# A change to a kernel

A Trainium2 kernel in Tile. Each change is traced through the code before it is run; then its result is given, and at the end why.

## The inputs

From the reference program:

~~~python
D_MODEL = 2048
BATCH = 1
SEQ = 512
DEPTH = 2
MIX_WIDTH = 2048
CONV_WIDTH = 1024
CONV_KERNEL = 31
MOBA_HEADS = 8
MOBA_HEAD_DIM = 128
MOBA_WIDTH = MOBA_HEADS * MOBA_HEAD_DIM
MOBA_BLOCK = 256
MOBA_TOPK = 3
MOBA_QCHUNK = 32
EVEN_IN = 3 * CONV_WIDTH + 4 * MOBA_WIDTH
DSA_HEADS = 16
DSA_HEAD_DIM = 128
DSA_WIDTH = DSA_HEADS * DSA_HEAD_DIM
Q_LORA = 512
KV_LORA = 256
IDX_HEADS = 16
IDX_DIM = 64
DSA_TOPK_MAX = 256
DSA_QCHUNK = 128
ODD_IN = Q_LORA + KV_LORA + IDX_DIM + IDX_HEADS + DSA_WIDTH
N_EVEN = (DEPTH + 1) // 2
N_ODD = DEPTH // 2
EPS = 1e-6
kernel_name = 'hybrid_conformer_moba_dsa_block'
_drawn_inputs = setup_inputs
def setup_inputs(seed: int = 0) -> dict:
    key = jax.random.key(seed)
    ks = jax.random.split(key, 24)
    f32 = jnp.float32
    out_mult = (2.0 * DEPTH) ** -0.5
    def w(k, shape, fan_in, mult=1.0):
        return jax.random.normal(k, shape, f32) * (mult * fan_in ** -0.5)
    def gain(k, shape):
        return 1.0 + 0.02 * jax.random.normal(k, shape, f32)
    def bias(k, shape):
        return 0.02 * jax.random.normal(k, shape, f32)
    return {
        'x': jax.random.normal(ks[0], (BATCH, SEQ, D_MODEL), f32),
        'even_norm': gain(ks[1], (N_EVEN, D_MODEL)),
        'even_w_in': w(ks[2], (N_EVEN, D_MODEL, EVEN_IN), D_MODEL),
        'even_b_glu': bias(ks[3], (N_EVEN, 2 * CONV_WIDTH)),
        'even_w_dw': w(ks[4], (N_EVEN, CONV_KERNEL, CONV_WIDTH), CONV_KERNEL),
        'even_b_dw': bias(ks[5], (N_EVEN, CONV_WIDTH)),
        'even_conv_ln_g': gain(ks[6], (N_EVEN, CONV_WIDTH)),
        'even_conv_ln_b': bias(ks[7], (N_EVEN, CONV_WIDTH)),
        'even_w_pw': w(ks[8], (N_EVEN, CONV_WIDTH, CONV_WIDTH), CONV_WIDTH),
        'even_b_pw': bias(ks[9], (N_EVEN, CONV_WIDTH)),
        'even_w_out': w(ks[10], (N_EVEN, MIX_WIDTH, D_MODEL), MIX_WIDTH, out_mult),
        'odd_norm': gain(ks[11], (N_ODD, D_MODEL)),
        'odd_w_in': w(ks[12], (N_ODD, D_MODEL, ODD_IN), D_MODEL),
        'odd_q_norm': gain(ks[13], (N_ODD, Q_LORA)),
        'odd_w_qb': w(ks[14], (N_ODD, Q_LORA, DSA_WIDTH), Q_LORA),
        'odd_kv_norm': gain(ks[15], (N_ODD, KV_LORA)),
        'odd_w_uk': w(ks[16], (N_ODD, DSA_HEADS, DSA_HEAD_DIM, KV_LORA), DSA_HEAD_DIM),
        'odd_w_uv': w(ks[17], (N_ODD, DSA_HEADS, KV_LORA, DSA_HEAD_DIM), KV_LORA),
        'odd_w_iq': w(ks[18], (N_ODD, Q_LORA, IDX_HEADS * IDX_DIM), Q_LORA),
        'odd_ik_ln_g': gain(ks[19], (N_ODD, IDX_DIM)),
        'odd_ik_ln_b': bias(ks[20], (N_ODD, IDX_DIM)),
        'odd_w_out': w(ks[21], (N_ODD, DSA_WIDTH, D_MODEL), DSA_WIDTH, out_mult),
        'final_norm': gain(ks[22], (D_MODEL,)),
    }
def setup_inputs(seed=0):
    import zlib
    import numpy as np
    out = dict(_drawn_inputs(seed))
    spreads = {}
    factors = {'even_norm': 8.0,
     'even_b_glu': 8.0,
     'even_b_dw': 8.0,
     'even_conv_ln_g': 8.0,
     'even_conv_ln_b': 8.0,
     'even_b_pw': 8.0,
     'odd_norm': 6.607,
     'odd_q_norm': 8.0,
     'odd_kv_norm': 8.0,
     'odd_ik_ln_g': 8.0,
     'odd_ik_ln_b': 8.0,
     'final_norm': 2.824}
    for name, (base, spread) in spreads.items():
        noise = np.random.default_rng([zlib.crc32(name.encode()), seed]).standard_normal(out[name].shape)
        drawn = base * np.exp(spread * noise) if base else spread * noise
        out[name] = jnp.asarray(drawn.astype(out[name].dtype))
    for name, factor in factors.items():
        out[name] = (out[name] * factor).astype(out[name].dtype)
    return out
~~~

## The kernel

This version passes the check below. Parts that the changes do not touch are left out, as marked.

~~~python
from contextlib import ExitStack
import concourse.bass as bass
import concourse.tile as tile
from concourse import mybir
F32 = mybir.dt.float32
F32R = mybir.dt.float32r
I32 = mybir.dt.int32
AF = mybir.ActivationFunctionType
OP = mybir.AluOpType
PSUM = bass.MemoryType.PSUM
DRAM = bass.MemoryType.DRAM
P = 128
T = 512
NT = T // P
DM = 2048
KC = DM // P
CW = 1024
NCW = CW // P
TAPS = 31
HE = 8
HO = 16
# ... lines 22 to 30 stand in the diff
BIG = 3.0e38
OUT = -3.4e38
CUT = -3.3e38
def f32(ap):
    return ap.bitcast(F32)
class Builder:
    def __init__(self, tc, ctx, d, out):
        self.tc = tc
        self.nc = tc.nc
        self.d = d
        self.out = out
        self.t = 30.0
        p = lambda name, **k: ctx.enter_context(tc.tile_pool(name=name, bufs=1, **k))
        self.sb = p("sb")
        self.ps = p("ps", space=PSUM)
        self.dr = p("dr", space=DRAM)
        self.n = 0
        self.marks = []
    def at(self, t):
        self.tc.cur_priority = int(1000 * max(t, 1.0))
# ... lines 51 to 57 stand in the diff
    def psum(self, tag):
        return self.ps.tile([P, 512], F32, tag="ps" + tag, name=self.name("ps" + tag), bufs=self.PB[tag])
    def const(self, name, shape, dt=F32):
        return self.sb.tile(list(shape), dt, tag="k_" + name, name=name, bufs=1)
    def mm3(self, ps, lh, ll, rh, rl, start, stop, first=False):
        mm = self.nc.tensor.matmul
        if first:
            mm(ps, lh, rh, start=start, stop=False)
            mm(ps, lh, rl, start=False, stop=False)
            return mm(ps, ll, rh, start=False, stop=stop)
        i = mm(ps, lh, rl, start=start, stop=False)
        mm(ps, ll, rh, start=False, stop=False)
        mm(ps, lh, rh, start=False, stop=stop)
        return i
    def split(self, src, th, tl, scale=None):
        nc = self.nc
        if scale is None:
            i = nc.scalar.activation(th, src, AF.Copy)
            nc.vector.tensor_tensor(tl, src, f32(th), op=OP.subtract)
        else:
# ... lines 78 to 120 stand in the diff
                for i, (wh, wl) in enumerate(w):
                    ws = slice((k - k0) * P, (k - k0 + 1) * P)
                    self.mm3(ps[i], wh[:, ws], wl[:, ws], xh, xl, k == 0, k == KC - 1, first=k < 4)
        self.t = t0 + 22
        return ps
    def colsum(self, src, rows=P, m=P):
        ps = self.psum("o")
        self.nc.tensor.matmul(ps[:m, :], self.ones[:rows, :m], src, start=True, stop=True)
        return ps[:m, :]
    def inv_rms(self, dst, sq, n, rows=P, t=None, cs=range(NT), gap=1.0):
        nc = self.nc
        at = (lambda o: None) if t is None else (lambda o: self.at(t + gap * o))
        at(0)
        sq = sq if isinstance(sq, list) else [sq]
        m = len(cs)
        ps = self.psum("o")
        for i, c in enumerate(cs):
            for j, a in enumerate(sq):
# ... lines 139 to 162 stand in the diff
        for c in range(NT):
            w = P * (c + 1)
            self.at(ts(c))
            ps = self.psum("s")
            cs = slice(c * P, (c + 1) * P)
            self.mm3(ps[:, :w], q[0][:, cs], q[1][:, cs], k[0][:, :w], k[1][:, :w], True, True)
            p = self.s(ptag)
            mn, sm = self.s("col", (P, 1)), self.s("col", (P, 1))
            nc.vector.tensor_tensor_reduce(out=p[:, :w], in0=ps[:, :w], in1=bias(c), scale=1.0, scalar=-OUT,
                                           op0=OP.add, op1=OP.min, accum_out=mn)
            nc.scalar.activation(p[:, :w], p[:, :w], AF.Exp, bias=mn, scale=-1.0, accum_out=sm)
            nc.vector.reciprocal(sm, sm)
            nc.vector.tensor_scalar(p[:, :w], p[:, :w], sm, None, op0=OP.mult)
            self.at(tt(c))
            if c == 0:
                px = [self.psum("x") for _ in range(3)]
            for j in range(c + 1):
                b, o = BLOCK[j]
                o += (c - j) * P
                nc.tensor.transpose(px[b][:, o:o + P], p[:, j * P:(j + 1) * P], self.ident)
        parts = []
        for b in (0, 1):
            ph, pl = self.s("pt", dt=F32R), self.s("pt", dt=F32R)
            self.split(px[b], ph, pl)
            parts.append((ph, pl))
        hl = self.s("pt", dt=F32R)
        self.split(px[2][:, :256], hl[:, :256], hl[:, 256:])
        parts.append((hl[:, :256], hl[:, 256:]))
        self.at(tv)
        po = self.psum("o")
        for j in range(NT):
            b, o = BLOCK[j]
            vh, vl = v(j)
            n = T - j * P
            self.mm3(po[:, j * P:], vh, vl, parts[b][0][:, o:o + n], parts[b][1][:, o:o + n], j == 0, j == NT - 1)
        return po
    def setup(self):
# ... lines 200 to 205 left out
        ps = self.psum("o")
# ... lines 207 to 210 left out
        self.ident = self.const("ident", (P, P))
        nc.vector.tensor_scalar(self.ident, jp, 0.0, None, op0=OP.is_equal)
# ... lines 213 to 220 left out
        self.at(0.5)
        nc.scalar.dma_start(self.xg, d["xg"])
        self.at(30)
        nc.sync.dma_start(self.cst, d["cst"])
        self.r = self.const("r", (P, T))
    def c(self, key, i=0, rows=P):
        o = COLS[key] + i
        return self.cst[:rows, o:o + 1]
    def load_x(self):
        nc, d = self.nc, self.d
        self.xs = []
        raw = []
# ... lines 233 to 242 stand in the diff
        with self.tc.issue_after(last):
            for k in range(KC):
                self.at(38 + 0.6 * k)
                sq = acc if k == 0 else self.s("tmp")
                nc.scalar.activation(sq, raw[k], AF.Square)
                if k:
                    nc.vector.tensor_tensor(acc, acc, sq, op=OP.add)
        self.inv_rms(self.r, acc, DM, t=54)
        self.at(self.t)
    def conv_in(self):
# ... lines 253 to 255 left out
        for n in range(NCW):
            if n == 0:
                pg, pv = self.gemm_pair(d["w_in"][NCW], d["w_in"][0])
                self.at(self.t)
            else:
                pg = self.gemm(d["w_in"][NCW + n], self.xs, tag="x" if n == 1 else "g")
            sg = self.s("tmp")
            nc.vector.tensor_tensor(sg, pg, self.r, op=OP.mult)
            nc.scalar.activation(sg, sg, AF.Sigmoid, bias=self.c("b_glu", NCW + n))
            if n:
                pv = self.gemm(d["w_in"][n], self.xs)
            va = self.s("tmp")
            nc.vector.tensor_tensor(va, pv, self.r, op=OP.mult)
            u = self.s("u", (P, TAPS - 1 + T))
# ... lines 270 to 280 stand in the diff
                    nc.vector.tensor_scalar(y, u[:, :T], self.c("w_dw", n * TAPS), self.c("b_dw", n),
                                            op0=OP.mult, op1=OP.add)
                else:
                    nc.vector.scalar_tensor_tensor(y, u[:, i:i + T], self.c("w_dw", n * TAPS + i), y,
                                                   op0=OP.mult, op1=OP.add)
            self.cy.append(y)
    def conv_norm(self, t):
        nc = self.nc
        def step():
            nonlocal t
            t += 1.8
            self.at(t)
        acc = self.s("row")
# ... lines 294 to 299 left out
        nc.scalar.activation(mu, self.colsum(acc), AF.Copy, scale=1.0 / CW)
# ... lines 301 to 304 left out
        acc = self.s("row")
        for n in range(NCW):
            step()
            sq = self.s("u") if n else acc
            nc.scalar.activation(sq, self.cy[n], AF.Square)
            if n:
                nc.vector.tensor_tensor(acc, acc, sq, op=OP.add)
        rs = self.s("row")
        t = self.inv_rms(rs, acc, CW, t=t + 4)
        for n in range(NCW):
            step()
            nc.vector.tensor_tensor(self.cy[n], self.cy[n], rs, op=OP.mult)
        t += 3
        for n in range(NCW):
            self.at(t + 0.1 * n)
            nc.scalar.activation(self.cy[n], self.cy[n], AF.Silu, scale=self.c("ln_g", n), bias=self.c("ln_b", n))
# ... lines 321 to 327 stand in the diff
            for w in range(3):
                ps = self.gemm(d["w_in"][(3 + w) * NCW + h], self.xs)
                z = self.s("tmp")
                if w == 0:
                    nc.vector.scalar_tensor_tensor(z, ps, -SCALE, self.r, op0=OP.mult, op1=OP.mult)
                else:
                    nc.vector.tensor_tensor(z, ps, self.r, op=OP.mult)
                if w == 2:
                    self.at(self.t + 2.5)
                    px = self.psum("x")
                    for j in range(NT):
                        nc.tensor.transpose(px[:, j * P:(j + 1) * P], z[:, j * P:(j + 1) * P], self.ident)
                    z = px
                zh, zl = self.s("T", dt=F32R), self.s("T", dt=F32R)
                self.split(z, zh, zl)
                parts.append((zh, zl))
            q, k, v = parts
            po = self.attention(q, k, lambda j: (v[0][:, j * P:(j + 1) * P], v[1][:, j * P:(j + 1) * P]),
                                lambda c: self.cmask[:, T - P * (c + 1):],
                                lambda c: th + 23 + 1.3 * c, lambda c: th + 32 + 1.3 * c, th + 42)
            ps = self.gemm(d["w_in"][6 * NCW + h], self.xs)
# ... lines 349 to 399 stand in the diff
        for i, z in enumerate(zs):
            if i == 0:
                nc.scalar.activation(acc, z, AF.Square)
            else:
                sq = self.s("u")
                nc.scalar.activation(sq, z, AF.Square)
                nc.vector.tensor_tensor(acc, acc, sq, op=OP.add)
        rs = self.s("row")
        self.inv_rms(rs, acc, n)
        parts = []
        for i, z in enumerate(zs):
            nc.vector.scalar_tensor_tensor(z, z, self.c(key, i), rs, op0=OP.mult, op1=OP.mult)
            zh, zl = self.s(tag, dt=F32R), self.s(tag, dt=F32R)
            self.split(z, zh, zl)
            parts.append((zh, zl))
        return parts
    def scaled(self, n, tag):
        ps = self.gemm(self.d["w_in2"][n], self.xs)
        z = self.s(tag)
        self.nc.vector.tensor_tensor(z, ps, self.r, op=OP.mult)
# ... lines 420 to 437 stand in the diff
        nc.scalar.activation(sq[:DI, :], ik[:DI, :], AF.Square)
        rs = self.s("row")
        self.inv_rms(rs, sq, DI, DI)
        nc.vector.scalar_tensor_tensor(ik[:DI, :], ik[:DI, :], self.c("ik_g", 0, DI), rs[:DI, :],
                                       op0=OP.mult, op1=OP.mult)
        nc.vector.tensor_scalar(ik[:DI, :], ik[:DI, :], self.c("ik_b", 0, DI), None, op0=OP.add)
        nc.sync.dma_start(ik[DI:, :], ik[:DI, :])
        lo, hi = slice(0, DI), slice(DI, P)
        ilh, ihl = self.s("T", dt=F32R), self.s("T", dt=F32R)
        nc.scalar.activation(ihl[lo, :], ik[lo, :], AF.Copy)
        nc.scalar.activation(ilh[hi, :], ik[hi, :], AF.Copy)
        nc.vector.tensor_tensor(ilh[lo, :], ik[lo, :], f32(ihl[lo, :]), op=OP.subtract)
        nc.vector.tensor_tensor(ihl[hi, :], ik[hi, :], f32(ilh[hi, :]), op=OP.subtract)
        h0, zh = self.s("T", dt=F32R), self.s("T", dt=F32R)
        nc.vector.memset(f32(h0[hi, :]), 0.0)
        nc.vector.memset(f32(zh[lo, :]), 0.0)
        nc.scalar.activation(h0[lo, :], ik[lo, :], AF.Copy)
        nc.scalar.activation(zh[hi, :], ik[hi, :], AF.Copy)
        gates = []
# ... lines 457 to 475 stand in the diff
                cross, main = (ilh, h0) if e == 0 else (ihl, zh)
                for c in range(1, NT):
                    w = P * (c + 1)
                    cs = slice(c * P - KTOP, (c + 1) * P - KTOP)
                    px = self.psum("s")
                    nc.tensor.matmul(px[:, :w], iq[:, cs], cross[:, :w], start=True, stop=False)
                    nc.tensor.matmul(px[:, :w], iq[:, cs], main[:, :w], start=False, stop=True)
                    rl = self.s("tmp")
                    nc.scalar.activation(rl[:, :w], px[:, :w], AF.Relu)
                    if h == 0:
                        nc.vector.tensor_scalar(sc[c][:, :w], rl[:, :w], iw[:, c, h:h + 1], None, op0=OP.mult)
# ... lines 487 to 497 left out
        for r in range(KTOP // 8):
            self.at(tk)
            tk += TKP
            m8 = [self.s("m8", (P, 8)) for _ in range(1, NT)]
            for c in range(1, NT):
                nc.vector.max(m8[c - 1], sc[c][:, :P * (c + 1)])
            for c in range(1, NT):
                a = sc[c][:, :P * (c + 1)]
                nc.vector.match_replace(out=a, in_to_replace=m8[c - 1], in_values=a, imm_value=OUT)
        for c in range(1, NT):
            a = sc[c][:, :P * (c + 1)]
            nc.vector.tensor_scalar(a, a, CUT, BIG, op0=OP.is_gt, op1=OP.mult)
        while len(gates) < HO:
            gate()
        def bias(c):
            return self.cmask[:, T - P:] if c == 0 else sc[c][:, :P * (c + 1)]
        self.ys = []
# ... lines 515 to 522 stand in the diff
                ps = self.psum("g")
                for a in range(2):
                    c = 2 * b + a
                    for k in range(2):
# ... lines 527 to 547 stand in the diff
                    else:
                        self.split(ps, zh, zl)
                    parts.append((zh, zl))
                k, q = parts
# ... lines 552 to 617 stand in the diff
def _columns():
# ... lines 619 to 625 stand in the diff
NCOLS = _columns()
def body(tc, d, out):
    with ExitStack() as ctx:
        b = Builder(tc, ctx, d, out)
        b.setup()
        b.load_x()
        b.even()
        b.odd()
        b.final()
    return b
def layout(inputs):
    import numpy as np
    I = {k: np.asarray(v) for k, v in inputs.items()}
    cont = np.ascontiguousarray
    def tiles(w):
# ... lines 641 to 651 stand in the diff
    a["w_iq"] = tiles(I["odd_w_iq"][0])
    qb = tiles(I["odd_w_qb"][0]).reshape(HO // 2, 2, P, 512).transpose(0, 2, 1, 3).reshape(HO // 2, P, 1024)
# ... lines 654 to 660 stand in the diff
    a["cst"] = cont(np.concatenate([
# ... lines 662 to 668 stand in the diff
    import numpy as np
# ... lines 670 to 681 stand in the diff
~~~

## The check

Each version is built for the chip and then run in the instruction-level simulator with its race detector on. The run must end, and the outputs must be finite and agree with the reference within bounds. A version can fail by a data race, a semaphore race, a deadlock, NaN or inf, wrong values, a read of memory that it has not written, or a refusal by the build. The simulator fills memory that was never written with NaN and refuses most reads of bytes that still belong to an earlier tile. Tile gives a tile its slot at its first write; tiles of one tag take their slots in the order in which the code first writes them, while other ready work may be reordered; a deadlock over slots is found when the kernel is built.

## Change 1, to the kernel above

~~~diff
--- before.py
+++ after.py
@@ -22,9 +22,10 @@
 HI = 16
 DI = 64
 KTOP = 128
+H = T // 2
 TKP = 4.0
 GI = 4
-PIECE = 512
+PIECE = 1024
 EPS = 1e-6
 SCALE = 128.0 ** -0.5
 IWS = 1.0 / 32.0
@@ -51,7 +52,7 @@
     def name(self, s):
         self.n += 1
         return f"{s}_{self.n}"
-    BUFS = dict(A1=16, A2=16, G=8, Y=16, T=8, C=8, tmp=4, p=2, wr=4, wh=3, wl=3, u=2, pt=8, row=2, col=24, m8=6)
+    BUFS = dict(Z=56, T=8, sc=3, tmp=4, p=2, W=11, u=2, pt=8, row=2, col=24, m8=6)
     def s(self, tag, shape=(P, T), dt=F32):
         return self.sb.tile(list(shape), dt, tag=tag, name=self.name(tag), bufs=self.BUFS[tag])
     PB = dict(g=2, s=2, x=3, o=1)
@@ -78,43 +79,145 @@
             i = nc.scalar.activation(th, src, AF.Copy, scale=scale)
             nc.vector.scalar_tensor_tensor(tl, src, scale, f32(th), op0=OP.mult, op1=OP.subtract)
         return getattr(i, "ins", i)
-    LEAD = 8.0
-    def weights(self, dram, t, tags=("wr", "wh", "wl"), queue=None):
-        n = dram.shape[-1]
+    LEAD = 10.0
+    def raw(self, dram, t):
         self.at(t - self.LEAD)
-        raw = self.s(tags[0], (P, PIECE))
-        wh = self.s(tags[1], (P, PIECE), F32R)
-        wl = self.s(tags[2], (P, PIECE), F32R)
-        (queue or self.nc.sync).dma_start(raw[:, :n], dram)
-        self.split(raw[:, :n], wh[:, :n], wl[:, :n])
+        w = self.s("W", (P, PIECE))[:, :dram.shape[-1]]
+        self.nc.sync.dma_start(w, dram)
+        return w
+    def parts(self, raw):
+        n = raw.shape[-1]
+        wh, wl = [self.s("W", (P, PIECE), F32R)[:, :n] for _ in range(2)]
+        self.split(raw, wh, wl)
         return wh, wl
-    STEP = 0.65
+    def weights(self, dram, t):
+        return self.parts(self.raw(dram, t))
+    STEP = 0.68
+    def gemms(self, drams, xs, tags, m=P, n=T, order=None):
+        nk = len(xs)
+        ps = [self.psum(tag) for tag in tags]
+        per = PIECE // P
+        t = self.t
+        for k0 in range(0, nk, per):
+            k1 = min(k0 + per, nk)
+            ks = [k for k in (order or range(nk)) if k0 <= k < k1]
+            for dram, p in zip(drams, ps):
+                wh, wl = self.weights(dram[:, k0 * m:k1 * m], t)
+                for k in ks:
+                    self.at(t)
+                    ws = slice((k - k0) * m, (k - k0 + 1) * m)
+                    xh, xl = xs[k]
+                    self.mm3(p[:m, :n], wh[:, ws], wl[:, ws], xh, xl, k0 == 0 and k == ks[0], k1 == nk and k == ks[-1])
+                    t += self.STEP
+        self.t = t
+        self.at(t)
+        return ps
     def gemm(self, dram, xs, m=P, tag="g", n=T):
-        nk = len(xs)
-        ps = self.psum(tag)
-        t0 = self.t
-        per = PIECE // P
-        cuts = list(range(0, nk, per)) + [nk]
-        for k0, k1 in zip(cuts, cuts[1:]):
-            nkk = k1 - k0
-            wh, wl = self.weights(dram[:, k0 * m:(k0 + nkk) * m], t0 + self.STEP * k0)
-            for k in range(nkk):
-                self.at(t0 + self.STEP * (k0 + k))
-                xh, xl = xs[k0 + k]
-                i = self.mm3(ps[:m, :n], wh[:, k * m:(k + 1) * m], wl[:, k * m:(k + 1) * m], xh, xl,
-                         k0 + k == 0, k0 + k == nk - 1)
-                if k0 + k == 0:
-                    self.marks.append((i.ins.name, t0))
-        self.t = t0 + self.STEP * nk
-        self.at(self.t)
-        return ps
+        return self.gemms([dram], xs, [tag], m, n)[0]
+    def op(self, src):
+        z = self.s("Z", dt=F32R)
+        self.split(src, z[:, :H], z[:, H:])
+        return z
+    def operands(self, b11, b12, b21, b22, plain=True):
+        nc = self.nc
+        ta, tb = self.s("p"), self.s("p")
+        t1, t2, t3, t4 = ta[:, :H], ta[:, H:], tb[:, :H], tb[:, H:]
+        nc.vector.tensor_tensor(t3, b22, b12, op=OP.subtract)
+        nc.vector.tensor_tensor(t1, b11, b12, op=OP.subtract)
+        nc.vector.scalar_tensor_tensor(t2, t1, -1.0, b22, op0=OP.mult, op1=OP.subtract)
+        nc.vector.scalar_tensor_tensor(t4, t2, -1.0, b21, op0=OP.mult, op1=OP.subtract)
+        o = dict(t3=self.op(t3))
+        if plain:
+            o["b11"] = self.op(b11)
+            o["b21"] = self.op(b21)
+        for key, src in (("t4", t4), ("t1", t1), ("t2", t2), ("b22", b22)):
+            o[key] = self.op(src)
+        return o
+    def unit(self, dw, ys, xt, tags):
+        nc = self.nc
+        td, tb = tags
+        t = self.t
+        Q = PIECE // T
+        KH = len(ys)
+        def piece(i, j, q):
+            return self.raw(dw[i][j][:, q * PIECE:(q + 1) * PIECE], t)
+        def product(ps, key, w, q):
+            nonlocal t
+            wh, wl = w
+            for kk in range(Q):
+                k = Q * q + kk
+                y = ys[k][key]
+                for m in range(2):
+                    self.at(t)
+                    ms = slice(m * P, (m + 1) * P)
+                    ml = slice(H + m * P, H + (m + 1) * P)
+                    ws = slice(kk * T, (kk + 1) * T)
+                    self.mm3(ps[m], y[:, ms], y[:, ml], wh[:, ws], wl[:, ws], k == 0 and key != "t2", k == KH - 1)
+                    t += self.STEP
+        def add(i, j, ps, op=OP.add):
+            for m in range(2):
+                x = xt[i][2 * j + m]
+                nc.vector.tensor_tensor(x, x, ps[m], op=op)
+        two = lambda tag: [self.psum(tag), self.psum(tag)]
+        D, A = two(td), two("g")
+        for q in range(KH // Q):
+            a11, a21 = piece(0, 0, q), piece(1, 0, q)
+            w1 = self.parts(a11)
+            nc.vector.tensor_tensor(a21, a21, a11, op=OP.add)
+            w3 = self.parts(a21)
+            product(A, "b11", w1, q)
+            product(D, "t3", w3, q)
+        self.at(t)
+        add(1, 1, D, OP.subtract)
+        add(0, 0, A)
+        B = two(tb)
+        for q in range(KH // Q):
+            product(B, "b21", self.parts(piece(0, 1, q)), q)
+        self.at(t)
+        add(0, 0, B)
+        D = two(td)
+        for q in range(KH // Q):
+            product(D, "t4", self.parts(piece(1, 1, q)), q)
+        self.at(t)
+        add(1, 0, D, OP.subtract)
+        E, F = two(tb), two(td)
+        for q in range(KH // Q):
+            a21, a22, a11, a12 = piece(1, 0, q), piece(1, 1, q), piece(0, 0, q), piece(0, 1, q)
+            nc.vector.tensor_tensor(a21, a21, a22, op=OP.add)
+            w1 = self.parts(a21)
+            nc.vector.tensor_tensor(a11, a11, a21, op=OP.add)
+            w2 = self.parts(a11)
+            nc.vector.tensor_tensor(a12, a12, a11, op=OP.add)
+            w4 = self.parts(a12)
+            product(E, "t1", w1, q)
+            product(A, "t2", w2, q)
+            product(F, "b22", w4, q)
+        self.t = t
+        self.at(t)
+        for m in range(2):
+            s = self.s("tmp")
+            nc.scalar.activation(s, E[m], AF.Copy)
+            nc.vector.tensor_tensor(s, s, A[m], op=OP.add)
+            for x, ps, op in ((xt[1][m], A[m], OP.subtract), (xt[1][2 + m], s, OP.subtract), (xt[0][2 + m], s, OP.add)):
+                nc.vector.tensor_tensor(x, x, ps, op=op)
+        for m in range(2):
+            x = xt[0][2 + m]
+            nc.vector.tensor_tensor(x, x, F[m], op=OP.add)
     def gemm_pair(self, da, db):
+        nc = self.nc
         ps = [self.psum("g"), self.psum("s")]
         t0 = self.t
         cuts = (0, 1, 4, 8, 12, 16)
         for k0, k1 in zip(cuts, cuts[1:]):
-            w = [self.weights(dram[:, k0 * P:k1 * P], t0 + 1.3 * k0 if k0 else 9.5, ("C", "T", "pt"),
-                              None if k0 else self.nc.scalar) for dram in (da, db)]
+            w = []
+            n = (k1 - k0) * P
+            for dram in (da, db):
+                self.at(t0 + 1.3 * k0 - 8 if k0 else 1.5)
+                raw = self.s("Z")[:, :n]
+                (nc.sync if k0 else nc.scalar).dma_start(raw, dram[:, k0 * P:k1 * P])
+                wh, wl = self.s("T", dt=F32R)[:, :n], self.s("pt", dt=F32R)[:, :n]
+                self.split(raw, wh, wl)
+                w.append((wh, wl))
             for k in range(k0, k1):
                 self.at(t0 + 1.3 * k)
                 xh, xl = self.xs[k]
@@ -139,24 +242,33 @@
                 nc.tensor.matmul(ps[:, i:i + 1], a[:rows, c * P:(c + 1) * P], self.ones[:rows, 0:1],
                                  start=j == 0, stop=j == len(sq) - 1)
         at(2)
-        v, y, r = [self.s("m8", (P, 8))[:, :m] for _ in range(3)]
-        nc.vector.tensor_scalar(v, ps[:, :m], 1.0 / n, EPS, op0=OP.mult, op1=OP.add)
+        r = self.root(ps[:, :m], n)
+        at(6)
+        ps = self.spread(r, at)
+        if dst is None:
+            return ps
+        nc.scalar.activation(dst, ps, AF.Copy)
+        return None if t is None else t + 11
+    def root(self, sq, n):
+        nc = self.nc
+        v, y, r = [self.s("m8", (P, 8))[:, :sq.shape[-1]] for _ in range(3)]
+        nc.vector.tensor_scalar(v, sq, 1.0 / n, EPS, op0=OP.mult, op1=OP.add)
         nc.scalar.activation(y, v, AF.Sqrt)
         nc.vector.reciprocal(y, y)
         nc.vector.tensor_tensor(r, y, y, op=OP.mult)
         nc.vector.scalar_tensor_tensor(r, r, -0.5, v, op0=OP.mult, op1=OP.mult)
         nc.vector.scalar_tensor_tensor(r, r, 1.5, y, op0=OP.add, op1=OP.mult)
+        return r
+    def spread(self, r, at=lambda o: None):
+        nc = self.nc
+        m = r.shape[-1]
         dg = self.s("u")
-        at(6)
         for i in range(m):
             nc.vector.tensor_scalar(dg[:, i * P:(i + 1) * P], self.ident, r[:, i:i + 1], None, op0=OP.mult)
         at(9)
         ps = self.psum("o")
         nc.tensor.matmul(ps[:, :m * P], self.ones, dg[:, :m * P], start=True, stop=True)
-        if dst is None:
-            return ps
-        nc.scalar.activation(dst, ps, AF.Copy)
-        return None if t is None else t + 11
+        return ps
     def attention(self, q, k, v, bias, ts, tt, tv, ptag="p"):
         nc = self.nc
         px = []
@@ -233,10 +345,9 @@
         acc = self.s("row")
         for k in range(KC):
             self.at(12 + 1.3 * k if k else 1)
-            x = self.s("Y")
+            x = self.s("Z")
             nc.sync.dma_start(x, d["xT"][:, k, :])
-            tag = "A1" if k < 8 else "A2"
-            xh, xl = self.s(tag, dt=F32R), self.s(tag, dt=F32R)
+            xh, xl = self.s("Z", dt=F32R), self.s("Z", dt=F32R)
             last = self.split(x, xh, xl, self.xg[:, k:k + 1])
             self.xs.append((xh, xl))
             raw.append(x)
@@ -270,11 +381,11 @@
             nc.vector.memset(u[:, :TAPS - 1], 0.0)
             nc.vector.scalar_tensor_tensor(u[:, TAPS - 1:], va, self.c("b_glu", n), sg, op0=OP.add, op1=OP.mult)
             pa = self.gemm(d["w_in"][2 * NCW + n], self.xs, tag="x" if n == 0 else "g")
-            g = self.s("G")
+            g = self.s("Z")
             nc.vector.tensor_tensor(g, pa, self.r, op=OP.mult)
             nc.scalar.activation(g, g, AF.Silu)
             self.ag.append(g)
-            y = self.s("C")
+            y = self.s("Z")
             for i in range(TAPS):
                 self.at(self.t + 10 + 1.6 * i)
                 if i == 0:
@@ -321,7 +432,7 @@
     def even(self):
         nc, d = self.nc, self.d
         self.conv_in()
-        self.ys = [None] * KC
+        ybs = []
         for h in range(HE):
             th = self.t
             parts = []
@@ -349,51 +460,72 @@
             g = self.s("T")
             nc.vector.tensor_tensor(g, ps, self.r, op=OP.mult)
             nc.scalar.activation(g, g, AF.Silu)
-            y = self.s("tmp")
+            y = self.s("Z")
             nc.vector.tensor_tensor(y, po, g, op=OP.mult)
-            yh, yl = self.s("Y", dt=F32R), self.s("Y", dt=F32R)
-            self.split(y, yh, yl)
-            self.ys[NCW + h] = (yh, yl)
+            ybs.append(y)
             self.t += 5.3
             if h == 1:
                 self.conv_norm(self.t)
         self.at(self.t - 5)
         cs = []
         for n in range(NCW):
-            ch, cl = self.s("A1" if n < 4 else "A2", dt=F32R), self.s("A1" if n < 4 else "A2", dt=F32R)
+            ch, cl = self.s("T", dt=F32R), self.s("pt", dt=F32R)
             self.split(self.cy[n], ch, cl)
             cs.append((ch, cl))
+        ys = []
         for n in range(NCW):
             ps = self.gemm(d["w_pw"][n], cs)
             y = self.s("tmp")
             nc.vector.scalar_tensor_tensor(y, ps, self.c("b_pw", n), self.ag[n], op0=OP.add, op1=OP.mult)
-            yh, yl = self.s("G", dt=F32R), self.s("T", dt=F32R)
-            self.split(y, yh, yl)
-            self.ys[n] = (yh, yl)
-        ys = self.ys[NCW:] + self.ys[:NCW]
-        self.x1 = []
-        self.xs = []
-        acc = self.s("row")
-        for n in range(KC):
-            self.at(self.t - 10)
-            x = self.s("tmp")
-            nc.sync.dma_start(x, d["xT"][:, n, :])
-            ps = self.gemm(d["w_out"][n], ys)
-            nc.vector.tensor_tensor(x, x, ps, op=OP.add)
-            tag = "A1" if n < 8 else "A2"
-            xh, xl = self.s(tag, dt=F32R), self.s(tag, dt=F32R)
-            self.split(x, xh, xl, self.c("odd_norm", n))
-            self.xs.append((xh, xl))
-            keep = self.dr.tile([P, T], F32, tag=f"x1_{n}", name=f"x1_{n}", bufs=1)
-            nc.sync.dma_start(keep, x)
-            self.x1.append(keep)
-            if n == 0:
-                nc.scalar.activation(acc, x, AF.Square)
-            else:
-                sq = self.s("u")
-                nc.scalar.activation(sq, x, AF.Square)
-                nc.vector.tensor_tensor(acc, acc, sq, op=OP.add)
-        self.inv_rms(self.r, acc, DM)
+            ys.append(self.operands(ybs[n][:, :H], ybs[n][:, H:], y[:, :H], y[:, H:]))
+        self.x1 = {}
+        self.xs = [None] * KC
+        self.order = [*range(8), *range(12, 16), *range(8, 12)]
+        sums = self.s("col", (P, 16))
+        pre = []
+        for u in range(2):
+            xt = self.tokens(u, lambda c, i: d["x"][c * P:(c + 1) * P, i * T:(i + 1) * T], ("T", "pt")[u])
+            self.unit(d["w_out"][u], ys, xt, ("sx", "xs")[u])
+            t = self.t
+            for i in (1, 0):
+                for c in range(NT):
+                    x = xt[i][c]
+                    self.at(t + (2 if u else 8))
+                    j = 2 * u + i
+                    keep = self.dr.tile([P, T], F32, tag=f"x1_{c}_{j}", name=f"x1_{c}_{j}", bufs=1)
+                    nc.sync.dma_start(keep, x)
+                    self.x1[c, j] = keep
+                    sq = self.s("u")
+                    nc.scalar.activation(sq, x, AF.Square, accum_out=sums[:, 4 * j + c:4 * j + c + 1])
+                for f in range(4):
+                    n = 8 * u + 4 * i + f
+                    self.at(t + (2 + f if u else 24 + 4 * i + f))
+                    px = self.psum("o")
+                    for c in range(NT):
+                        nc.tensor.transpose(px[:, c * P:(c + 1) * P], xt[i][c][:, f * P:(f + 1) * P], self.ident)
+                    xh, xl = self.s("Z", dt=F32R), self.s("Z", dt=F32R)
+                    self.split(px, xh, xl, self.c("odd_norm", n))
+                    self.xs[n] = (xh, xl)
+        self.at(self.t + 6)
+        v = self.total(sums)
+        nc.scalar.activation(self.r, self.spread(self.root(v, DM)), AF.Copy)
+        self.at(self.t)
+    def tokens(self, u, dram, tag):
+        xt = []
+        self.at(self.t - 8)
+        for i in range(2):
+            xt.append([])
+            for c in range(NT):
+                x = self.s(tag)
+                self.nc.sync.dma_start(x, dram(c, 2 * u + i))
+                xt[i].append(x)
+        return xt
+    def total(self, sums):
+        nc = self.nc
+        v = self.s("m8", (P, 8))
+        nc.vector.tensor_tensor(v, sums[:, :8], sums[:, 8:], op=OP.add)
+        nc.vector.tensor_tensor(v[:, :4], v[:, :4], v[:, 4:], op=OP.add)
+        return v[:, :4]
     def normed(self, zs, n, key, tag):
         nc = self.nc
         acc = self.s("row")
@@ -420,18 +552,24 @@
         return z
     def odd(self):
         nc, d = self.nc, self.d
-        cq = self.normed([self.scaled(n, "C") for n in range(4)], 512, "q_norm", "G")
-        ckv = self.normed([self.scaled(4 + n, "C") for n in range(2)], 256, "kv_norm", "T")
+        zq = []
+        for ps in self.gemms([d["w_in2"][n] for n in range(3)], self.xs, "ggs", order=self.order):
+            z = self.s("pt")
+            nc.vector.tensor_tensor(z, ps, self.r, op=OP.mult)
+            zq.append(z)
+        zq.append(self.scaled(3, "pt"))
+        cq = self.normed([z for z in zq], 512, "q_norm", "Z")
+        ckv = self.normed([self.scaled(4 + n, "pt") for n in range(2)], 256, "kv_norm", "T")
         m = DI + HI
         ps = self.gemm(d["w_ikw"], self.xs, m=m)
-        z = self.s("C")
+        z = self.s("sc")
         nc.vector.tensor_tensor(z[:m, :], ps[:m, :], self.r[:m, :], op=OP.mult)
         iw = self.const("iw", (P, NT, HI))
         px = self.psum("x")
         for c in range(NT):
             nc.tensor.transpose(px[:, c * P:c * P + m], z[:m, c * P:(c + 1) * P], self.ident[:m, :m])
             nc.vector.tensor_scalar(iw[:, c, :], px[:, c * P + DI:c * P + m], IWS, None, op0=OP.mult)
-        ik = self.s("C")
+        ik = self.s("sc")
         mu = self.colsum(z[:DI, :], DI, DI)
         nc.vector.scalar_tensor_tensor(ik[:DI, :], mu, -1.0 / DI, z[:DI, :], op0=OP.mult, op1=OP.add)
         sq = self.s("u")
@@ -457,19 +595,19 @@
         def gate():
             n = len(gates)
             ps = self.gemm(d["w_in2"][6 + n], self.xs)
-            g = self.s("Y")
+            g = self.s("Z")
             nc.vector.tensor_tensor(g, ps, self.r, op=OP.mult)
             nc.scalar.activation(g, g, AF.Silu)
             gates.append(g)
         gate()
         gate()
-        sc = {c: self.s("C") for c in range(1, NT)}
+        sc = {c: self.s("sc") for c in range(1, NT)}
         for i in range(HI // 2):
             ps = self.gemm(d["w_iq"][i], [(a[:, KTOP:], b[:, KTOP:]) for a, b in cq], n=T - KTOP)
             for e in range(2):
                 h = 2 * i + e
                 own, other = (lo, hi) if e == 0 else (hi, lo)
-                iq = self.s("C", dt=F32R)
+                iq = self.s("pt", dt=F32R)
                 n = T - KTOP
                 nc.scalar.activation(iq[own, :n], ps[own, :n], AF.Copy)
                 nc.vector.tensor_tensor(iq[other, :n], ps[own, :n], f32(iq[own, :n]), op=OP.subtract)
@@ -515,8 +653,7 @@
         D = 9.9
         for pair in range(HO // 2):
             t0 = self.t
-            wv, wk, wq0, wq1 = [self.weights(d["w_qk"][pair, :, 512 * i:512 * (i + 1)], t0 + (0, 2.6, 3.9, 12.5)[i])
-                                for i in range(4)]
+            (wkv, wq) = [self.weights(d["w_qk"][pair, :, PIECE * i:PIECE * (i + 1)], t0 + (0, 3.9)[i]) for i in range(2)]
             self.at(t0)
             v = []
             for b in range(2):
@@ -527,21 +664,23 @@
                         cs = slice(c * P, (c + 1) * P)
                         ws = slice(256 * k, 256 * (k + 1))
                         self.mm3(ps[:, 256 * a:256 * (a + 1)], ckv[k][0][:, cs], ckv[k][1][:, cs],
-                                 wv[0][:, ws], wv[1][:, ws], k == 0, k == 1)
-                vh, vl = self.s("A2", dt=F32R), self.s("A2", dt=F32R)
-                self.split(ps, vh, vl)
-                v.append((vh, vl))
+                                 wkv[0][:, ws], wkv[1][:, ws], k == 0, k == 1)
+                w = self.s("W", (P, PIECE), F32R)
+                self.split(ps, w[:, :T], w[:, T:])
+                v.append((w[:, :T], w[:, T:]))
+            keep, rest = self.s("Z"), self.s("tmp")
             for e in range(2):
                 h = 2 * pair + e
                 th = t0 + D * e + (0 if e else 2.6)
                 parts = []
-                for i, (w, xs, o) in enumerate(((wk, ckv, 256 * e), ((wq0, wq1)[e], cq, 0))):
+                for i, (w, xs, o) in enumerate(((wkv, ckv, 512 + 256 * e), (wq, cq, 512 * e))):
                     self.at(th + 1.3 * i)
                     ps = self.psum("g")
                     for k in range(len(xs)):
                         ws = slice(o + P * k, o + P * (k + 1))
                         self.mm3(ps, w[0][:, ws], w[1][:, ws], xs[k][0], xs[k][1], k == 0, k == len(xs) - 1)
-                    zh, zl = self.s("A2", dt=F32R), self.s("A2", dt=F32R)
+                    z = self.s("W", (P, PIECE), F32R)
+                    zh, zl = z[:, :T], z[:, T:]
                     if i:
                         nc.scalar.activation(zh, ps, AF.Copy, scale=-SCALE)
                         nc.vector.scalar_tensor_tensor(zl, ps, -SCALE, f32(zh), op0=OP.mult, op1=OP.subtract)
@@ -552,66 +691,50 @@
                 def vj(j):
                     o = 256 * (j % 2) + P * e
                     return v[j // 2][0][:, o:o + P], v[j // 2][1][:, o:o + P]
-                po = self.attention(q, k, vj, bias, lambda c: th + 6.5 + 1.2 * c, lambda c: th + 12 + 1.2 * c, th + 19, "C")
-                y = self.s("tmp")
-                nc.vector.tensor_tensor(y, po, gates[h], op=OP.mult)
-                yh, yl = self.s("Y", dt=F32R), self.s("A1", dt=F32R)
-                self.split(y, yh, yl)
-                self.ys.append((yh, yl))
+                po = self.attention(q, k, vj, bias, lambda c: th + 6.5 + 1.2 * c, lambda c: th + 12 + 1.2 * c, th + 19, "T")
+                for half, y in enumerate((keep, rest)):
+                    hs = slice(half * H, (half + 1) * H)
+                    nc.vector.tensor_tensor(y[:, e * H:(e + 1) * H], po[:, hs], gates[h][:, hs], op=OP.mult)
+            o = self.operands(keep[:, :H], rest[:, :H], keep[:, H:], rest[:, H:], plain=False)
+            self.ys.append((keep, o))
             self.t = t0 + 2 * D
     def final(self):
         nc, d = self.nc, self.d
-        late = 3
-        x2, x1 = [], []
-        acc = self.s("row")
-        lasts = []
-        def take(n, x, ps, hs):
-            nc.vector.tensor_tensor(x[:, hs], x[:, hs], ps, op=OP.add)
-            sq = self.s("u") if n else acc
-            nc.scalar.activation(sq[:, hs], x[:, hs], AF.Square)
-            if n == KC - 1:
-                lasts.append(sq)
-            elif n:
-                nc.vector.tensor_tensor(acc[:, hs], acc[:, hs], sq[:, hs], op=OP.add)
-            nc.scalar.activation(x2[n][:, hs], x[:, hs], AF.Copy, scale=self.c("final_norm", n))
-        for n in range(KC):
-            self.at(self.t - 10)
-            x = self.s("tmp")
-            nc.sync.dma_start(x, self.x1[n])
-            x1.append(x)
-            x2.append(self.s("G" if n < 8 else "C"))
-            if n < KC - late:
-                take(n, x, self.gemm(d["w_out2"][n], self.ys), slice(0, T))
-        ws = []
-        for i in range(late):
-            for k0 in range(0, KC, PIECE // P):
-                n = KC - late + i
-                ws.append(self.weights(d["w_out2"][n, :, k0 * P:k0 * P + PIECE],
-                                       self.t + 5.2 * i + 0.325 * k0, ("wr",) + (("A2", "A2") if i < 2 else ("T", "T"))))
+        ys = []
+        for k, (keep, o) in enumerate(self.ys):
+            self.at(self.t - 6 + k)
+            o["b11"] = self.op(keep[:, :H])
+            self.at(self.t + k)
+            o["b21"] = self.op(keep[:, H:])
+            ys.append(o)
+        self.at(self.t)
+        fn = [self.s(tag) for tag in ("sc", "sc", "sc", "row")]
+        for j in range(4):
+            nc.sync.dma_start(fn[j], d["fn"][:, j * T:(j + 1) * T])
         warm = self.s("m8", (P, 8))
         nc.scalar.activation(warm, self.ones[:, :8], AF.Sqrt)
-        H = T // 2
-        for half in range(2):
-            hs = slice(half * H, (half + 1) * H)
-            for i in range(late):
-                n = KC - late + i
-                ps = self.psum("g")
-                for k in range(KC):
-                    self.at(self.t + 0.325 * k)
-                    wh, wl = ws[i * 4 + k // 4]
-                    o = slice(k % 4 * P, (k % 4 + 1) * P)
-                    yh, yl = self.ys[k]
-                    self.mm3(ps[:, :H], wh[:, o], wl[:, o], yh[:, hs], yl[:, hs], k == 0, k == KC - 1)
-                self.t += 5.2
-                self.at(self.t)
-                take(n, x1[n], ps[:, :H], hs)
-            r = self.inv_rms(None, [acc, lasts[half]], DM, t=None if half else self.t + 2, gap=0.5,
-                             cs=range(half * NT // 2, (half + 1) * NT // 2))
-            for n in range(0, KC, 2):
-                o = self.s(("wr", "wh", "wl")[n // 2 % 3], (P, PIECE))
-                for i in range(2):
-                    nc.vector.tensor_tensor(o[:, i * H:(i + 1) * H], x2[n + i][:, hs], r[:, :H], op=OP.mult)
-                nc.sync.dma_start(self.out[:, n:n + 2, hs], o.rearrange("p (n t) -> p n t", t=H))
+        sums = self.s("col", (P, 16))
+        xa = {}
+        for u in range(2):
+            xt = self.tokens(u, lambda c, j: self.x1[c, j], ("pt", "T")[u])
+            self.unit(d["w_out2"][u], ys, xt, ("sx", "xs")[u])
+            for i in (1, 0):
+                for c in range(NT):
+                    x = xt[i][c]
+                    j = 2 * u + i
+                    sq = self.s("u")
+                    nc.scalar.activation(sq, x, AF.Square, accum_out=sums[:, 4 * j + c:4 * j + c + 1])
+                    nc.vector.tensor_tensor(x, x, fn[j], op=OP.mult)
+                    xa[c, j] = x
+        r = self.root(self.total(sums), DM)
+        for c in range(NT):
+            for j in range(4):
+                x = xa[c, j]
+                if j % 2:
+                    nc.scalar.activation(x, x, AF.Copy, scale=r[:, c:c + 1])
+                else:
+                    nc.vector.tensor_scalar(x, x, r[:, c:c + 1], None, op0=OP.mult)
+                nc.sync.dma_start(self.out[c * P:(c + 1) * P, j * T:(j + 1) * T], x)
 BLOCK = ((0, 0), (1, 0), (2, 0), (1, 384))
 COLS = {}
 TCKW = dict(schedule_with_timeline_sim=True)
@@ -619,7 +742,7 @@
     o = 0
     for key, n in (("b_glu", 2 * NCW), ("b_dw", NCW), ("w_dw", NCW * TAPS), ("ln_g", NCW),
                    ("ln_b", NCW), ("b_pw", NCW), ("odd_norm", KC), ("q_norm", 4), ("kv_norm", 2),
-                   ("final_norm", KC), ("ik_g", 1), ("ik_b", 1)):
+                   ("ik_g", 1), ("ik_b", 1)):
         COLS[key] = o
         o += n
     return o
@@ -641,11 +764,14 @@
         k, n = w.shape
         return cont(w.reshape(k // P, P, n // P, P).transpose(2, 1, 0, 3)).reshape(n // P, P, k)
     a = {}
+    a["x"] = I["x"][0]
     a["xT"] = cont(I["x"][0].T.reshape(KC, P, T).transpose(1, 0, 2))
     a["w_in"] = tiles(I["even_w_in"][0])
     a["w_pw"] = tiles(I["even_w_pw"][0])
+    def quarters(w):
+        return cont(w.reshape(2, 8, P, 2, 2, T).transpose(3, 4, 0, 2, 1, 5)).reshape(2, 2, 2, P, 8 * T)
     wo = I["even_w_out"][0]
-    a["w_out"] = tiles(np.concatenate([wo[CW:], wo[:CW]], axis=0))
+    a["w_out"] = quarters(np.concatenate([wo[CW:], wo[:CW]], axis=0))
     w2 = I["odd_w_in"][0]
     a["w_in2"] = tiles(np.concatenate([w2[:, :768], w2[:, 848:]], axis=1))
     a["w_ikw"] = cont(w2[:, 768:848].reshape(KC, P, 80).transpose(1, 0, 2)).reshape(P, KC * 80)
@@ -654,7 +780,8 @@
     uk = I["odd_w_uk"][0].reshape(HO // 2, 2, P, 2, P).transpose(0, 4, 1, 3, 2).reshape(HO // 2, P, 512)
     uv = I["odd_w_uv"][0].reshape(HO // 2, 2, 2, P, P).transpose(0, 3, 2, 1, 4).reshape(HO // 2, P, 512)
     a["w_qk"] = cont(np.concatenate([uv, uk, qb], axis=2))
-    a["w_out2"] = tiles(I["odd_w_out"][0])
+    a["w_out2"] = quarters(I["odd_w_out"][0].reshape(8, 2, P, DM).transpose(1, 0, 2, 3).reshape(DM, DM))
+    a["fn"] = cont(np.broadcast_to(I["final_norm"], (P, DM)))
     col = lambda v: v.reshape(-1, P).T
     a["xg"] = cont(col(I["even_norm"][0]))
     pad = lambda v: np.concatenate([v, v]).reshape(P, 1)
@@ -662,7 +789,7 @@
         col(I["even_b_glu"][0]), col(I["even_b_dw"][0]),
         I["even_w_dw"][0].reshape(TAPS, NCW, P).transpose(2, 1, 0).reshape(P, NCW * TAPS),
         col(I["even_conv_ln_g"][0]), col(I["even_conv_ln_b"][0]), col(I["even_b_pw"][0]), col(I["odd_norm"][0]),
-        col(I["odd_q_norm"][0]), col(I["odd_kv_norm"][0]), col(I["final_norm"]),
+        col(I["odd_q_norm"][0]), col(I["odd_kv_norm"][0]),
         pad(I["odd_ik_ln_g"][0]), pad(I["odd_ik_ln_b"][0])], axis=1))
     return a
 def kernel(**inputs):
@@ -670,12 +797,11 @@
     import concourse.bacc as bacc
     from concourse.bass_utils import run_bass_kernel_spmd
     arrays = {f"in_{k}": v for k, v in layout(inputs).items()}
-    nc = bacc.Bacc("TRN2", target_bir_lowering=False, num_devices=1)
+    nc = bacc.Bacc("TRN2", target_bir_lowering=False, num_devices=1, dynamic_dma_scratch_size=1024)
     d = {k[3:]: nc.dram_tensor(k, v.shape, mybir.dt.from_np(v.dtype), kind="ExternalInput").ap()
          for k, v in arrays.items()}
-    out = nc.dram_tensor("outT", (P, KC, T), F32, kind="ExternalOutput").ap()
+    out = nc.dram_tensor("outT", (T, DM), F32, kind="ExternalOutput").ap()
     with tile.TileContext(nc, **TCKW) as tc:
         body(tc, d, out)
     r = run_bass_kernel_spmd(nc, [arrays], core_ids=[0])
-    o = r.results[0]["outT"]
-    return np.ascontiguousarray(o.transpose(2, 1, 0)).reshape(1, T, DM)
+    return np.asarray(r.results[0]["outT"]).reshape(1, T, DM)
~~~

### Trace

1. The diff, hunk by hunk.
 - Constants: `H = 256`, `PIECE = 1024`.
 - BUFS: Z=56, W=11 (4 KiB each), sc=3. A1, A2, G, Y, C and wr/wh/wl are gone.
 - `raw`/`parts`/`weights`/`gemms`: tag W, PSUM tags by list.
 - `op`, `operands`, `unit`: new 2x2 block product with seven products. Tags Z, p, W, tmp; PSUM g, s, x.
 - `gemm_pair`: raw in Z, parts in T and pt.
 - `root`/`spread`: `inv_rms` split up.
 - `load_x`, `conv_in`: Z.
 - `even`: `ybs` in Z, operands in Z, x1 kept in DRAM as [P,T] token tiles, transposes through "o".
 - `odd`: zq in pt, sc tag, gates in Z, `keep` in Z, `rest` in tmp.
 - `final`: two more operands per k, then two units, output token-major.
 - Layout: `quarters`, `x`, `fn`; the final_norm columns go. Bacc gets `dynamic_dma_scratch_size=1024`.

2. Does SBUF hold it? Bytes per partition:
 - Z 114688, T 16384, sc 6144, tmp 8192, p 4096, W 45056.
 - u 2x2176 = 4352, pt 16384, row 4096, col 24x64 = 1536, m8 192.
 - Sum 221120.
 - Visible constants: r 2048, ident 512, cst 320x4 = 1280, iw 256; ones, cmask and xg taken as 512, 2048, 64. Sum 6720.
 - Total 227840. The Trainium skill's SBUF page gives 224 KiB active; less 1 KiB of scratch is 228352, so at most about 500 bytes remain.
 - The same count of the old version gives 212800 against about 208 KiB, so unseen constants take at most about 200 bytes. It fits if the scratch argument is honoured. No printed DMA is issued from gpsimd.

3. Z in `load_x`, `gemm_pair` and `conv_in`. There are 48 tiles from `load_x` (raw, xh, xl for 16 k), then 10 raws in `gemm_pair`. The 57th needs a free slot; earlier pair raws are freed by their own splits, and x raws by their squares. Later 32 xs + 8 ag + 8 cy + 8 ybs = 56. That is exactly full, with nothing else demanded until xs and cy fall away. No cycle.

4. Z in `even`'s operands. Each n writes seven tiles: t3, b11, b21, t4, t1, t2, b22. Before n=0, ag and ybs hold 16. At n=7: 49 operands of earlier n plus ybs[7] = 50. Six more make 56, and the seventh (b22) needs one more. The last reader of ybs[7] is `o["b11"] = self.op(b11)`, the second of the seven, or the `p` arithmetic before it. It is therefore released without b22, and b21/b22 come from a tmp tile. This place closes, at exactly 56.

5. Unit 0's `self.xs` tiles want Z while 56 operands are live. Is that circular? Unit 1 comes later and takes its slots from W, pt, tmp and PSUM g/s/x, none of which waits for those xs. Unit 1's reads free the operands, and then xs is written. The transposes wait on "o" only. It is slow but not a cycle.

6. PSUM in a unit, first one: tags ("s","x"). D takes both s slots, A both g, B two of three x. The second D takes s once `add(1, 1, D, ...)` has read it; E takes x once B is added; F takes s. A stays in g throughout and `t2` runs without start in those banks. No other start on A's banks intervenes, so the written bits persist.

7. Algebra of `unit`. From `operands`: t3 = b22-b12, t1 = b11-b12, t2 = b12-b11-b22, t4 = b22-b12+b11-b21. Test with a11=1, b12=1 and the rest 0; the block (1,0) should be 0.
 - D = (a21+a11)t3 = -1, and `add(1, 1, D, OP.subtract)` sends it to (1,1) only.
 - The later `D = two(td)` with key "t4" starts afresh (`k == 0 and key != "t2"`) and holds a22*t4 = 0.
 - A = a11*b11 + (a11+a21+a22)t2 = 0+1.
 - xt[1][m] gets -0 and -1, so -1 instead of 0.
 The first D never reaches block (1,0). The other blocks: (0,0) = a11b11+a12b21 = 0, right; (0,1) = E+A+F = -1+1+1*0 = 0 plus the missing-term check: E = (a21+a22)t1 = 0, A = 1, F = (a12+a11+a21+a22)b22 = 0.

8. Correction of the sum in step 7: E is 0, not -1, so (0,1) = 1, which is a11*b12 and right. (1,1) = -D-(E+A) = 1-1 = 0, right. Only (1,0) is wrong, by the whole D product. This is a value fault that any finished run would show.

9. Z in `odd`. xs 32, cq 8, gates 16: 56 exactly. At pair 0 xs is free once the gates are made. Each pair adds `keep` and five operands (`plain=False`). Pair 7: cq 8, gates 2, keep 8, earlier operands 35 = 53. The cq and the gates are released after their last reads, before the last five. After the loop 8 keep + 40 = 48 remain. No block here.

10. Z in `final`, loop by hand. For each k, `o["b11"] = self.op(keep[:, :H])` and then `o["b21"] = self.op(keep[:, H:])`: two new tiles, with `keep` released only after the second has read it.
 - k=0: 48, 49, 50, keep[0] out, 49.
 - k=1: 50, 51, out, 50.
 - k=3: ends at 52.
 - k=6: ends at 55.
 - k=7: b11 makes 56; b21 would be tile 57.
 `b21`'s first write needs a slot while its own source keep[7] sits in one, and keep[7] is not released before b21 has read it.

11. Can any other Z tile be released first? The 56 are keep[7], b11[7], five operands of k=7 and 49 of k=0..6. All operands are read again in the second unit.
 - Can unit 1 run ahead? In unit 0, B (tag x, two of three slots) ends only with b21[7].
 - E then needs two x slots: one is free, the second waits for B.
 - Unit 1's D has tag x after E, and its A has tag g behind unit 0's A, whose last readers come after E.
 - So unit 1's reads cannot happen before b21[7]. No release is possible under any priority.
 The cycle is b21[7] slot, keep[7] release, b21[7] read. Slots are given in the build, so the build meets it.

12. Remaining places, briefly. `fn` takes three sc and one row, whose earlier tiles are done. T in `odd`: ckv 4 plus four index tiles = 8, and attention takes T after the index tiles fall free. `sums` is fully written, 16 columns, before `total`. The `quarters` shape (2,2,2,P,4096) matches `dw[i][j]` slices of 1024, two k per piece.

13. Weighing. Two faults stand: the missing D term in block (1,0), seen only if the program runs, and the demand for 57 Z tiles with 56 slots, which holds on every schedule and is met at build. The slot cycle is forecast to come first, as a deadlock; wrong values would follow were it absent.

Verdict before the run: it deadlocks (chance of passing: 3 in 100).

### Result

The version deadlocked.

~~~text
DeadlockException: Deadlock detected!
Tile Z_2315_11478 (needed by I-11479, InstActivation from kernel.py::76) is waiting for a slot of tag 'Z' of pool 'sb' (bufs=56); all of that tag's slots are held by Z_1756_9423, Z_1757_9426, Z_1758_9429, Z_1759_9432, Z_1760_9435, Z_1833_9708, Z_1834_9711, Z_1835_9714, Z_1836_9717, Z_1837_9720, Z_1910_9993, Z_1911_9996, Z_1912_9999, Z_1913_10002, Z_1914_10005, Z_1987_10278, Z_1988_10281, Z_1989_10284, Z_1990_10287, Z_1991_10290, Z_2064_10563, Z_2065_10566, Z_2066_10569, Z_2067_10572, Z_2068_10575, Z_2141_10848, Z_2142_10851, Z_2143_10854, Z_2144_10857, Z_2145_10860, Z_2218_11133, Z_2219_11136, [cut]
Tile psx_2387_11817 (needed by I-11846, InstMatmult from kernel.py::69) is waiting for a slot of tag 'psx' of pool 'ps' (bufs=3); all of that tag's slots are held by psx_2358_11664, psx_2359_11665, psx_2386_11816.
Tile W_2417_11953 (needed by I-11955, InstTensorTensor from kernel.py::77) is waiting for a slot of tag 'W' of pool 'sb' (bufs=11); all of that tag's slots are held by W_2370_11722, W_2371_11723, W_2394_11829, W_2395_11830, W_2404_11888, W_2405_11889, W_2412_11942, W_2413_11944, W_2414_11947, W_2415_11948, W_2416_11952.
If the tiles on a line above must be live at the same time, raise bufs= for their tag or give some of them another tag.
  line 804, in kernel: with tile.TileContext(nc, **TCKW) as tc:
~~~

## Trying a fix

Steps 10 and 11 found it: `Z_2315` is `b21[7]`, tile 57 of 56; `psx_2387` (`E[1]`) waits behind B's `psx_2358`, `psx_2359`, and `W_2417` follows. The Z list is cut. The last `keep` can leave Z. Steps 7 and 8's missing D term is mended too.

~~~diff
--- before.py
+++ after.py
@@ -170,4 +170,5 @@
         self.at(t)
         add(1, 1, D, OP.subtract)
+        add(1, 0, D, OP.subtract)
         add(0, 0, A)
         B = two(tb)
@@ -669,5 +670,5 @@
                 self.split(ps, w[:, :T], w[:, T:])
                 v.append((w[:, :T], w[:, T:]))
-            keep, rest = self.s("Z"), self.s("tmp")
+            keep, rest = self.s("Z" if pair < HO // 2 - 1 else "tmp"), self.s("tmp")
             for e in range(2):
                 h = 2 * pair + e
~~~

Z now enters `final` with 47 tiles, ends k=6 at 54 and reaches exactly 56 at `b21[7]`. The last `keep` and `rest` use two of four tmp slots, so SBUF does not grow. The first D now reaches block (1,0), which supplies the missing product. B can end, so E and W move on. The remaining risks are the SBUF margin of at most about 500 bytes, reckoned with guessed constants, and rounding in the seven-product form. Chance of passing: 82 in 100.

The patched version stopped with an error in the simulator.

~~~text
RuntimeError: I-5882: start=False matmul into psg_978_5535 outside an open accumulation group in that PSUM bank (none started, already stopped, or the data belongs to another group): missing start=True?
~~~

### A second try, on top of the first

The build now passes, so the slot deadlock is gone; a fault that it hid shows in the simulator. `psg_978` is a g tile, and the only product in `unit` that begins without start is "t2" into A, by `k == 0 and key != "t2"`. The product "b11" on the same A passes stop at `k == KH - 1`, so its group is closed before "t2" writes with `start=False`; step 6 looked at the written bits only. The change brought both flags in with `product`. Every other first matmul of a product has start set. Holding one group open would put the reads by `add(0, 0, A)` inside it; a repair can instead make two closed groups and sum them elsewhere. This needs no read of an open group: A's first product belongs in all four blocks, so it is applied there at once.

~~~diff
--- before.py
+++ after.py
@@ -153,5 +153,5 @@
                     ml = slice(H + m * P, H + (m + 1) * P)
                     ws = slice(kk * T, (kk + 1) * T)
-                    self.mm3(ps[m], y[:, ms], y[:, ml], wh[:, ws], wl[:, ws], k == 0 and key != "t2", k == KH - 1)
+                    self.mm3(ps[m], y[:, ms], y[:, ml], wh[:, ws], wl[:, ws], k == 0, k == KH - 1)
                     t += self.STEP
         def add(i, j, ps, op=OP.add):
@@ -172,4 +172,7 @@
         add(1, 0, D, OP.subtract)
         add(0, 0, A)
+        add(0, 1, A)
+        add(1, 0, A, OP.subtract)
+        add(1, 1, A, OP.subtract)
         B = two(tb)
         for q in range(KH // Q):
@@ -183,4 +186,5 @@
         add(1, 0, D, OP.subtract)
         E, F = two(tb), two(td)
+        A = two("g")
         for q in range(KH // Q):
             a21, a22, a11, a12 = piece(1, 0, q), piece(1, 1, q), piece(0, 0, q), piece(0, 1, q)
~~~

Each product now opens and closes its own group. The first A enters (0,0) and (0,1) with plus, (1,0) and (1,1) with minus, the signs with which the closing lines apply the sum. The second A takes the g slots once those adds have read the first; the adds wait only on token tiles and products already made, so no cycle forms. SBUF is unchanged. A further hidden fault or rounding beyond the bounds remains possible. Chance of passing: 84 in 100.

The patched version passed the check.

The build then got past Z, and the last version passes; it was not run on a chip. The patch cures the slot fault. It gives up `A` carrying one sum through `unit` and adds six vector instructions to each call of `unit`, beside the two of the `D` mend. No run tested the D mend or the extra A adds alone. One phrase is false: "the signs with which the closing lines apply the sum". Those lines never touch (0,0), whose plus is the older `add(0, 0, A)`.

## Why change 1 failed

The rule is the message's: every slot of the tag is held and no holder can be released first. Before the change, `odd` split a `y` in tmp into Y and A1, so source and results never competed for one tag.

The second run adds a rule, from its own message: in the simulator, for matmuls called as `mm3` calls them here, one with `start=False` must fall in an accumulation group that is still open in its bank, and stop closes the group. The message speaks of the group and not of the written bits. The Trainium skill's page on PSUM says that the mark of a group's last matmul has no observable effect on trn2, so there the bits would have let "t2" add as intended. The second try therefore meets the simulator's rule on groups and does not mend a fault that a chip would show. The missing `D` term is a separate matter of algebra: in this form the product (a21+a11)t3 belongs in both (1,1) and (1,0).

On a chip. The build stops while the instructions are being ordered, so no program exists and nothing reaches a chip.

The trace in hindsight. The forecast was right. Step 10 decided it, with its count from 48 to 55 and then a 57th tile, and step 11 closed the way out. In step 7, "-1+1+1*0" is false: `E` is (a21+a22)t1 = 0 there, as step 8 corrects. The builds bear out steps 4, 5 and 9, since ordering got past those places. Step 6 concludes from the written bits that "t2" may run without start, and passes over the stop at the end of "b11", which the second run refused. Step 13 counts two faults and says that wrong values would follow without the deadlock; it misses this refusal, which stops the run before any output can be compared. The missing `D` term of steps 7 and 8 is real by the algebra. No run showed it, because it was mended along with the slots, and the patched version subtracts `D` from (1,0) as well.

To carry over. When operands are split out of a kept tile into the same tag, count the tag's live tiles at the last trip with the source still held, and check whether any holder's last reader can run before the new tile is written. When a product resumes in a PSUM tile, check the stop flag of the product before it as well as its own start flag.
